# A change to a kernel

A Trainium2 kernel in raw Bass. Each change is traced through the code before it is run; then its result is given, and at the end why.

## The inputs

From the reference program:

~~~python
D_MODEL = 1024
BATCH = 1
SEQ = 256
DEPTH = 1
RET_HEADS = 4
RET_QK_DIM = 128
RET_V_DIM = 256
RET_CHUNK = 128
ROPE_BASE = 10000.0
MOBA_HEADS = 8
MOBA_HEAD_DIM = 128
MOBA_BLOCK = 256
MOBA_TOPK = 3
MOBA_Q_CHUNK = 16
D_FF = 2816
CONV_WIDTH = 3
NORM_EPS = 1e-6
RET_QK = RET_HEADS * RET_QK_DIM
RET_V = RET_HEADS * RET_V_DIM
MOBA_W = MOBA_HEADS * MOBA_HEAD_DIM
IN_SPLITS = (RET_QK, RET_QK, RET_V, RET_V, MOBA_W, MOBA_W, MOBA_W)
D_IN = RET_QK * 2 + RET_V * 2 + MOBA_W * 3
kernel_name = "hybrid_retention_moba_convffn"
_drawn_inputs = setup_inputs
def setup_inputs(seed: int = 0) -> dict:
    key = jax.random.key(seed)
    ks = jax.random.split(key, 18)
    f32 = jnp.float32
    def nrm(k, shape, fan_in):
        return jax.random.normal(k, shape, f32) * (fan_in ** -0.5)
    def gain(k, shape):
        return 1.0 + 0.02 * jax.random.normal(k, shape, f32)
    def small(k, shape):
        return 0.02 * jax.random.normal(k, shape, f32)
    L = DEPTH
    return {
        "x": jax.random.normal(ks[0], (BATCH, SEQ, D_MODEL), f32),
        "attn_norm": gain(ks[1], (L, D_MODEL)),
        "w_in": nrm(ks[2], (L, D_MODEL, D_IN), D_MODEL),
        "ret_norm_gain": gain(ks[3], (L, RET_V)),
        "ret_norm_bias": small(ks[4], (L, RET_V)),
        "moba_q_gain": gain(ks[5], (L, MOBA_HEAD_DIM)),
        "moba_k_gain": gain(ks[6], (L, MOBA_HEAD_DIM)),
        "w_ret_o": nrm(ks[7], (L, RET_V, D_MODEL), RET_V),
        "w_moba_o": nrm(ks[8], (L, MOBA_W, D_MODEL), MOBA_W),
        "w_gate": nrm(ks[9], (L, D_MODEL, 2 * D_MODEL), D_MODEL),
        "b_gate": small(ks[10], (L, 2 * D_MODEL)),
        "w_out": nrm(ks[11], (L, D_MODEL, D_MODEL), D_MODEL),
        "ffn_norm": gain(ks[12], (L, D_MODEL)),
        "w_up": nrm(ks[13], (L, D_MODEL, 2 * D_FF), D_MODEL),
        "conv_w": nrm(ks[14], (L, CONV_WIDTH, 2 * D_FF), CONV_WIDTH),
        "conv_b": small(ks[15], (L, 2 * D_FF)),
        "w_down": nrm(ks[16], (L, D_FF, D_MODEL), D_FF),
    }
def setup_inputs(seed=0):
    import zlib
    import numpy as np
    out = dict(_drawn_inputs(seed))
    spreads = {}
    factors = {'attn_norm': 3.532,
     'ret_norm_gain': 8.0,
     'ret_norm_bias': 8.0,
     'moba_q_gain': 8.0,
     'moba_k_gain': 8.0,
     'b_gate': 8.0,
     'ffn_norm': 12.365,
     'conv_b': 12.013}
    for name, (base, spread) in spreads.items():
        noise = np.random.default_rng([zlib.crc32(name.encode()), seed]).standard_normal(out[name].shape)
        drawn = base * np.exp(spread * noise) if base else spread * noise
        out[name] = __import__('jax').numpy.asarray(drawn.astype(out[name].dtype))
    for name, factor in factors.items():
        out[name] = (out[name] * factor).astype(out[name].dtype)
    return out
~~~

## The kernel

This version passes the check below. Parts that the changes do not touch are left out, as marked.

~~~python
import math
import numpy as np
import concourse.bass as bass
from concourse import mybir
from contextlib import ExitStack
P = 128
SEQ, D = 256, 1024
NT = SEQ // P
KT = D // P
RET_HEADS, RET_QK, RET_V = 4, 128, 256
MOBA_HEADS, HEAD = 8, 128
D_FF = 2816
# ... lines 13 to 19 left out
DOWN_HALVES = D_FF // P // 2
WARM_UP = 7
X_PIECES = ((0, 1), (1, 2), (2, 4), (4, 8))
# ... lines 23 to 29 stand in the diff
GATES = (GATE_R0, GATE_M0, GATE_R1, GATE_M1)
DOWN_FIRST_HALF = 2 * (UP0 + UP_BLOCKS)
OUT_PIECES = ((0, 0, 512), (0, 512, 1024), (1, 0, 512), (1, 512, 768), (1, 768, 1024))
# ... lines 33 to 42 left out
def hybrid_layer(nc, x, x_chan0, x_chan1, x_chan2, x_chan3, weights, gate_bias_in, cols, ident_in, mask_in, rotary_in, decay_in, out):
# ... lines 44 to 50 left out
    with ExitStack() as ctx:
        def sb(name, shape, dt=f32):
            return ctx.enter_context(nc.sbuf_tensor(name, shape, dt))
        def sem(name):
            return ctx.enter_context(nc.semaphore(name))
        raw = [sb(f"w_raw{r}", [P, HALF_ELEMS]) for r in range(SLOTS)]
        inv_x = sb("inv_x", [P, 2])
        h_hi = sb("h_hi", [P, KT, SEQ], f32r)
        h_lo = sb("h_lo", [P, KT, SEQ], f32r)
# ... lines 60 to 78 left out
        area = sb("area", [P, 8192])
        x_head = sb("xs", [P, 2 * KT + 2048])
        w_pair = [w_pair0, w_pair1, w_pair2, w_pair3]
        xs, gain_col = x_head[:, 2 * KT:], x_head[:, 0:KT]
# ... lines 83 to 86 left out
        rotary = area[:, 0:512]
        cos_row, sin_row = (rotary.rearrange("p (t w c) -> p t w c", t=NT, w=2)[:, :, w] for w in range(2))
        rot_tok = [ys[:, 1024 * q:1024 * q + 1024].rearrange("p (t d) -> p t d", t=NT) for q in range(2)]
        rot_sine = [area[:, 2048 + 1024 * q:3072 + 1024 * q].rearrange("p (t d) -> p t d", t=NT) for q in range(2)]
        rot_planes = [[xs[:, 1024 * q + 512 * t:1024 * q + 512 * t + 512].bitcast(u16) for t in range(NT)] for q in range(2)]
        rot_turned = [[ys[:, 1024 * q + 512 * t:1024 * q + 512 * t + 512].bitcast(u16) for t in range(NT)] for q in range(2)]
        decay = area[:, 512:2048]
        ret_t = area[:, 0:2048].rearrange("p (k s) -> p k s", k=KT)
        qr_t = area[:, 2048:3072].rearrange("p (h s) -> p h s", h=RET_HEADS)
        kr_t = area[:, 3072:4096].rearrange("p (h s) -> p h s", h=RET_HEADS)
        v_r = [part[:, KT:2 * KT, :].rearrange("p (t h) d -> p t h d", t=NT) for part in (a_hi, a_lo)]
        ret_p = [part[:, 0:6, :].rearrange("p k s -> p (k s)").rearrange("p (h s) -> p h s", h=RET_HEADS)
                 for part in (a_hi, a_lo)]
        qm_t = area[:, 2048:4096].rearrange("p (h s) -> p h s", h=MOBA_HEADS)
        km_t = area[:, 4096:6144].rearrange("p (h s) -> p h s", h=MOBA_HEADS)
        g_t = area[:, 6144:8192].rearrange("p (k s) -> p k s", k=KT)
        v_m = area[:, 6144:8192].rearrange("p (g t d) -> p g t d", g=2, t=NT)
        probs_t = area[:, 2048:5120].rearrange("p (h s) -> p h s", h=MOBA_HEADS)
        PAD = 2
        u_in = area[:, 0:2 * 4 * (PAD + SEQ)].rearrange("p (b m s) -> p b m s", b=2, m=4)
        conv = area[:, 2064:2064 + 2048].rearrange("p (b m s) -> p b m s", b=2, m=4)
        xg_hi, xg_lo = h_hi, h_lo
        square_out = a_hi[:, 2 * KT:2 * KT + 4, :].rearrange("p k s -> p (k s)")
        square_out2 = a_lo[:, 2 * KT:2 * KT + 4, :].rearrange("p k s -> p (k s)")
        discard = a_hi[:, 2 * KT:2 * KT + 4, :].rearrange("p k (i c) -> p (k i) c", c=P)
        prod = conv[:, :, 2:4, :]
        x_tok = xs[:, :].rearrange("p (t d) -> p t d", t=NT)
        x_t = xs[:, :].rearrange("p (k s) -> p k s", k=KT)
# ... lines 115 to 119 left out
        summed_ret = [part.rearrange("p (t d) -> p t d", t=NT) for part in (area[:, 0:1024], ys[:, 0:1024])]
        summed_moba = area[:, 1024:2048].rearrange("p (t d) -> p t d", t=NT)
        gate_dst = {GATE_R0: summed_ret[0], GATE_R1: summed_ret[1], GATE_M0: summed_moba, GATE_M1: summed_moba}
        gate_bias = {GATE_R0: xs[:, 1536:2048], GATE_R1: xs[:, 1536:2048], GATE_M0: ys[:, 1536:2048], GATE_M1: ys[:, 1536:2048]}
        merged_planes = [area[:, 2048 + 512 * t:2560 + 512 * t].bitcast(u16) for t in range(NT)]
        merged_turned = [area[:, 3072 + 512 * t:3584 + 512 * t].bitcast(u16) for t in range(NT)]
        merged = area[:, 4096:5120].rearrange("p (k s) -> p k s", k=4)
        merged_late = area[:, 5120:5632].rearrange("p (k s) -> p k s", k=4)
        m_hi, m_lo = a_hi[:, 0:KT, :], a_lo[:, 0:KT, :]
# ... lines 129 to 139 left out
        PAIR = 2 * 3 * P
# ... lines 141 to 153 left out
        bank = [ctx.enter_context(nc.psum_tensor(f"bank{i}", [P, 512], f32)) for i in range(8)]
# ... lines 155 to 165 left out
        half_used = sem("half_used")
# ... lines 167 to 177 left out
        rot_ready = sem("rot_ready")
        rot_planes_ready = sem("rot_planes_ready")
        rot_was_turned = [[sem(f"rot_was_turned{q}{t}") for t in range(NT)] for q in range(2)]
        rot_joined = sem("rot_joined")
# ... lines 182 to 247 left out
        def ubank(u):
            return bank[4 + u % 4]
        def wait_unit_read(eng, u):
            eng.wait_ge(unit_read[u % 4], u // 4 + 1)
        def wait_bank_read(eng, b, j):
# ... lines 253 to 260 stand in the diff
            first = SHIFT if moving else 0
            return [w_pair[r][:, first + HALF_ELEMS * i:first + HALF_ELEMS * i + HALF_ELEMS] for i in range(2)]
        block = ctx.enter_context(nc.Block())
        @block.sync
        def _(sp):
            def load_quarters(n, q0):
                q1 = q0 + HEAD_CUTS[n][1]
                part = weights[n, 32 * q0:32 * q1, :].rearrange("g (s c) -> (g s) c", c=512 * (q1 - q0))
                sp.dma_start(raw[n][:, 512 * q0:512 * q1], part).then_inc(head_loaded[n, q0], 16)
            def load_x_chan(c, piece):
                k0, k1 = X_PIECES[c]
                a, z = 2 * KT + SEQ * k0 if k0 else 0, 2 * KT + SEQ * k1
# ... lines 273 to 317 left out
            def turn_gates(q):
                if q == 0:
                    sp.wait_ge(unit_made, unit("ret_scores", RET_HEADS - 1) + 1)
                else:
                    sp.wait_ge(ret_p_split, RET_HEADS)
# ... lines 323 to 347 left out
            TURN_FIRST = 2 * Q_M0 + 9
            BIAS_LOADS = {TURN_FIRST + 5: 0, 2 * GATE_R0 + 6: 1, 2 * RET_O0 + 8: 2, 2 * GATE_M0 + 11: 3}
            MERGED_TURNS, LATE_TURN = 2 * MOBA_O0 + 9, 2 * MOBA_O1 + 7
            def turn_rotated(q):
                for t in range(NT):
# ... lines 353 to 359 stand in the diff
            UP_LOADS = 2 * UP0 + 4
            for n in range(2 * SLOTS, UP_LOADS):
                sp.wait_ge(lo_ready, n - SLOTS + 1)
                sp.dma_start(raw[n % SLOTS][:, :], weights[n]).then_inc(raw_loaded[n % SLOTS], 16)
                if n in ROT_TURNS:
                    turn_rotated(ROT_TURNS[n])
# ... lines 366 to 403 left out
        def _(pool):
# ... lines 405 to 412 left out
            def split_words(q):
                for t in range(NT):
                    wait_bank_read(pool, Q_M0 + q, t)
# ... lines 416 to 430 left out
            for q in range(2):
                for t in range(NT):
                    pool.wait_ge(rot_ready, 2 * q + t + 1)
                    nc.gpsimd.tensor_copy(rot_planes[q][t].rearrange("p (w c) -> p w c", w=2),
                                          rot_tok[q][:, t].bitcast(u16).rearrange("p (c w) -> p w c", w=2))\
                        .then_inc(rot_planes_ready, 1)
            for q in range(2):
                for t in range(NT):
                    wait_bank_read(pool, G_R0 + q, t)
# ... lines 440 to 444 left out
            def split_ret(t):
                wait_unit_read(pool, unit("ret_out", RET_HEADS - 1))
# ... lines 447 to 461 left out
            for g in range(2):
                for j in range(2):
# ... lines 464 to 468 left out
                    part = (ys if g else xs)[:, PAIR * j:PAIR * j + PAIR]
# ... lines 470 to 474 left out
            for (k0, k1), piece in zip(X_PIECES, (x_chan0[:, 2 * KT:2 * KT + SEQ], x_chan1, x_chan2, x_chan3)):
# ... lines 476 to 504 left out
                    .then_inc(x_planes_ready, 1)
        @block.tensor
# ... lines 507 to 513 stand in the diff
                if u >= 4:
                    wait_unit_read(pe, u - 4)
                return ubank(u)
            def token_half(out_banks, n, tiles, first, last, s=(h_hi, h_lo)):
                hi, lo = (w.rearrange("p (k c) -> p k c", k=4) for w in w_parts(n))
                for kk, t in [(kk, t) for kk in range(4) for t in range(NT)]:
                    k = tiles[kk]
                    s_hi, s_lo = (part[:, k, P * t:P * t + P] for part in s)
                    o = out_banks[t][:, :]
                    mm(o, s_hi, hi[:, kk, :], start=(first and kk == 0), stop=False)
# ... lines 524 to 548 stand in the diff
                for h in range(2):
                    n = 2 * b + h
                    pe.wait_ge(lo_ready, n + 1)
                    if h == 0:
                        wait_bank_free(b)
                    token_half([block_bank(b, t) for t in range(NT)], n, range(4 * h, 4 * h + 4), h == 0, h == 1, s)\
                        .then_inc(half_used, 1)
                    if h == 0 and between:
                        between()
            def one_tile(o, n, t, h, s):
                hi, lo = (w.rearrange("p (k c) -> p k c", k=4) for w in w_parts(n))
                for kk in range(4):
                    k = 4 * h + kk
                    s_hi, s_lo = (part[:, k, P * t:P * t + P] for part in s)
                    mm(o, s_hi, hi[:, kk, :], start=(k == 0), stop=False)
                    mm(o, s_hi, lo[:, kk, :], start=False, stop=False)
                    ins = mm(o, s_lo, hi[:, kk, :], start=False, stop=(k == KT - 1))
                return ins
            def channel_half(banks, n, slot, r_hi, r_lo, h, first_bank_done=None):
                hi, lo = (w.rearrange("p (k c) -> p k c", k=4) for w in w_parts(n, slot))
                for m in range(4):
                    o = banks[m // 2][:, SEQ * (m % 2):SEQ * (m % 2) + SEQ]
                    for kk in range(4):
                        k = 4 * h + kk
                        s_hi, s_lo = hi[:, kk, P * m:P * m + P], lo[:, kk, P * m:P * m + P]
                        mm(o, s_hi, r_hi[:, k, :], start=(k == 0 and m % 2 == 0), stop=False)
                        mm(o, s_hi, r_lo[:, k, :], start=False, stop=False)
                        ins = mm(o, s_lo, r_hi[:, k, :], start=False, stop=(k == KT - 1 and m % 2 == 1))
# ... lines 577 to 588 left out
            def keep_warm(count):
                for _ in range(count):
                    ins = mm(bank[7][:, :].rearrange("p (b c) -> p b c", b=4), zeros, zeros_4, start=True, stop=True)
                return ins
            keep_warm(WARM_UP).then_inc(warm_done, 1)
# ... lines 594 to 600 stand in the diff
                    mm(o[:, SEQ:SEQ + P], kr_t[:, h, P:SEQ], qr_t[:, h, P:SEQ], start=False, stop=True)\
                        .then_inc(unit_made, 1)
            def split_product(o, stationary, moving, start, stop):
                (s_hi, s_lo), (m_hi, m_lo) = stationary, moving
                mm(o, s_hi, m_hi, start=start, stop=False)
                mm(o, s_hi, m_lo, start=False, stop=False)
                return mm(o, s_lo, m_hi, start=False, stop=stop)
            def tail_ret_out():
                wait_bank_read(pe, V_R0, 1)
                wait_bank_read(pe, V_R1, 1)
                for h in range(RET_HEADS):
                    pe.wait_ge(ret_p_split, h + 1)
                    o = start_unit("ret_out", h)
                    v0, v1 = ([part[:, t, h, :] for part in v_r] for t in range(NT))
                    p0, p1, p2 = ([part[:, h, P * c:P * c + P] for part in ret_p] for c in range(3))
                    split_product(o[:, 0:RET_V], p0, v0, True, False)
                    split_product(o[:, RET_V:2 * RET_V], p1, v0, False, False)
                    split_product(o[:, RET_V:2 * RET_V], p2, v1, False, True).then_inc(unit_made, 1)
            def tail_scores(g):
                for j in range(4):
                    h = 4 * g + j
                    if j == 0:
                        pe.wait_ge(heads_joined, 2 * JOIN_ORDER.index(g) + 2)
                        pe.wait_ge(keys_scaled, 2 * g + 2)
                    o = start_unit(f"scores{g}", j)
                    mm(o[:, 0:P], qm_t[:, h, 0:P], km_t[:, h, 0:P], start=True, stop=False)
                    mm(o[:, P:P + SEQ], qm_t[:, h, P:SEQ], km_t[:, h, :], start=False, stop=True)\
                        .then_inc(unit_made, 1)
            def tail_moba_out(g):
                pe.wait_ge(pairs_joined, 2 * g + 2)
                if g == 0:
                    wait_bank_read(pe, V_M0, 1)
                    wait_bank_read(pe, V_M1, 1)
                for j in range(2):
                    o = start_unit(f"moba_out{g}", j)
                    for i in range(2):
                        h = 4 * g + 2 * j + i
                        v0, v1 = (v_m[:, g, t, HEAD * (h % 4):HEAD * (h % 4) + HEAD] for t in range(NT))
                        mm(o[:, SEQ * i:SEQ * i + SEQ], v0, probs_t[:, h, 0:SEQ], start=(i == 0), stop=False)
                        ins = mm(o[:, SEQ * i + P:SEQ * i + SEQ], v1, probs_t[:, h, SEQ:SEQ + P],
# ... lines 641 to 653 stand in the diff
            token_block(V_M0)
            token_block(V_M1)
            tail_scores(0)
            token_block(GATE_R0)
            tail_scores(1)
            pe.wait_ge(ret_split, 4)
            token_block(RET_O0, (a_hi, a_lo))
            token_block(GATE_M0)
            token_block(GATE_R1, between=lambda: tail_moba_out(0))
            token_block(RET_O1, (a_hi, a_lo), between=lambda: tail_moba_out(1))
            wait_unit_read(pe, unit("moba_out1", 1))
            token_block(MOBA_O0, (a_hi[:, KT:2 * KT], a_lo[:, KT:2 * KT]))
            token_block(GATE_M1)
            wait_bank_free(MOBA_O1)
            for t in range(NT):
                for h in range(2):
                    n = 2 * MOBA_O1 + h
                    pe.wait_ge(lo_ready, n + 1)
                    ins = one_tile(block_bank(MOBA_O1, t)[:, :], n, t, h, [part[:, KT:2 * KT, :] for part in (a_hi, a_lo)])
                    if t == 1:
                        ins.then_inc(half_used, 1)
                    elif h == 1:
                        ins.then_inc(late_tile_summed, 1)
            for q in range(4):
# ... lines 678 to 686 left out
                channel_half(banks, n, n % SLOTS, m_hi, m_lo, h, out_summed if h else None).then_inc(half_used, 1)
# ... lines 688 to 697 left out
            for h in range(2):
# ... lines 699 to 701 left out
                for t in range(NT):
# ... lines 703 to 705 left out
                    if t == 1:
                        ins.then_inc(half_used, 1)
# ... lines 708 to 710 left out
            def up_tile(n, slot, jj, free, t, h):
# ... lines 712 to 715 left out
                hi, lo = (w.rearrange("p (k c) -> p k c", k=4) for w in w_parts(n, slot))
# ... lines 717 to 723 left out
                if t == 1:
                    ins.then_inc(half_used, 1)
# ... lines 726 to 734 left out
            for j in range(DOWN_HALVES):
# ... lines 736 to 738 left out
                hi, lo = (w.rearrange("p (k n c) -> p k n c", k=2, n=2) for w in w_parts(n))
                last = j == DOWN_HALVES - 1
                if last:
                    for t, first, end in OUT_PIECES:
# ... lines 743 to 748 left out
                        for kk in range(2):
                            s_hi, s_lo = (a[:, 2 * j + kk, P * t:P * t + P] for a in (a_hi, a_lo))
                            mm(o, s_hi, hi[:, kk, c, c0:c1], start=(alone and kk == 0), stop=False)
                            mm(o, s_hi, lo[:, kk, c, c0:c1], start=False, stop=False)
                            ins = mm(o, s_lo, hi[:, kk, c, c0:c1], start=False, stop=(kk == 1))
                        ins.then_inc(piece_summed, 1)
                    break
                for kk, t in [(kk, t) for kk in range(2) for t in range(NT)]:
                    k = 2 * j + kk
                    s_hi, s_lo = (a[:, k, P * t:P * t + P] for a in (a_hi, a_lo))
                    for c in range(2):
                        mm(bank[4 + 2 * t + c][:, :], s_hi, hi[:, kk, c, :], start=(k == 0), stop=False)
                        mm(bank[4 + 2 * t + c][:, :], s_hi, lo[:, kk, c, :], start=False, stop=False)
                    for c in range(2):
                        ins = mm(bank[4 + 2 * t + c][:, :], s_lo, hi[:, kk, c, :], start=False,
                                 stop=(c == 1 and t == 1 and kk == 1 and j == DOWN_HALVES - 2))
                ins.then_inc(half_used, 1)
        @block.scalar
        def _(act):
            A = nc.scalar.activation
            nc.scalar.preload_act_table(ACT.Square)
            def split(n, r=None, count=None):
                r = n % SLOTS if r is None else r
                act.wait_ge(raw_loaded[r], 16 * (n // SLOTS + 1) if count is None else count)
                if not isinstance(n, int) or n >= SLOTS:
                    act.wait_ge(half_used, n - (SLOTS - 1))
                A(w_parts(n, r)[0], raw[r][:, :], ACT.Copy).then_inc(hi_ready, 1)
            def split_quarter(n, q):
# ... lines 777 to 779 left out
                A(w_parts(n)[0][:, c], raw[n][:, c], ACT.Copy).then_inc(piece_hi, 1)
            def xg_high(k):
                A(xg_hi[:, k, :], x_t[:, k, :], ACT.Identity, scale=gain_col[:, k:k + 1]).then_inc(xg_hi_ready, 1)
            for c, (k0, k1) in enumerate(X_PIECES):
# ... lines 784 to 790 stand in the diff
                            act.wait_ge(x_loaded[t], 16)
                            A(scratch, y_tok[:, t, :], ACT.Square, accum_out=ss_x[:, t:t + 1]).then_inc(sums_x[t], 1)
            def copy_block(b, dst):
                for t in range(NT):
                    act.wait_ge(half_used, 2 * b + 2)
# ... lines 796 to 805 stand in the diff
                    wait_unit_read(act, unit("ret_scores", h))
                    A(ret_p[0][:, h, :], ret_probs[:, h, :], ACT.Copy).then_inc(ret_p_hi_ready, 1)
            def join_words(dst, turned):
                return A(dst.bitcast(u16).rearrange("p h (s w) -> p w h s", w=2), turned, ACT.Copy)
# ... lines 810 to 816 stand in the diff
                for t in range(NT):
                    act.wait_ge(heads_joined, 2 * JOIN_ORDER.index(2 + g) + t + 1)
                    part = km_t[:, 4 * g:4 * g + 4, P * t:P * t + P]
                    A(part, part, ACT.Identity, scale=col[:, COL_K_GAIN:COL_K_GAIN + 1]).then_inc(keys_scaled, 1)
            def silu_gates(b):
                act.wait_ge(half_used, 2 * b + 2)
                for t in range(NT):
                    A(gate_tok[b - G_R0][:, t], block_bank(b, t)[:, :], ACT.Silu, scale=inv_x[:, t:t + 1]).then_inc(bank_read[b % 2], 1)
            def square_heads(b):
                act.wait_ge(half_used, 2 * b + 2)
                if b > Q_M0:
                    act.wait_ge(sums_qk, 2 * (b - Q_M0))
                for t in range(NT):
                    for h in range(4):
                        ins = A(discard[:, 4 * t + h, :], block_bank(b, t)[:, HEAD * h:HEAD * h + HEAD], ACT.Square,
                                scale=inv_x[:, t:t + 1],
                                accum_out=ss_qk[:, b - Q_M0, 4 * t + h:4 * t + h + 1])
                    ins.then_inc(sums_qk, 1)
            def sigmoid_gates(b):
                for t in range(NT):
                    wait_bank_read(act, b, t)
                    A(gate_dst[b][:, t], gate_dst[b][:, t], ACT.Sigmoid).then_inc(gates_ready, 1)
            def ret_join():
                for t in range(NT):
                    act.wait_ge(ret_turned_done[t], 32)
                for t in range(NT):
                    join_words(ret_t[:, :, P * t:P * t + P],
                               ret_turned[t].rearrange("p (w k s) -> p w k s", w=2, s=P)).then_inc(ret_joined, 1)
            def ret_scale():
                act.wait_ge(ret_joined, NT)
                for k in range(KT):
# ... lines 848 to 852 left out
            def ret_high(g):
                for j in range(2 * g, 2 * g + 2):
                    act.wait_ge(ret_gated, j + 1)
                    A(a_hi[:, 2 * j:2 * j + 2, :], ret_t[:, 2 * j:2 * j + 2, :], ACT.Copy).then_inc(ret_hi_ready, 1)
# ... lines 857 to 871 left out
            def merged_join(i):
                act.wait_ge(merged_was_turned[i], 16)
                dst = merged[:, :, P * i:P * i + P] if i < 2 else merged_late
                join_words(dst, merged_turned[i % 2].rearrange("p (w k s) -> p w k s", w=2, s=P)).then_inc(merged_joined, 1)
            def merged_first_high():
                act.wait_ge(merged_joined, NT)
                A(m_hi[:, 0:4, :], merged, ACT.Copy).then_inc(merged_hi_ready, 1)
            def merged_late_high(t):
                if t == 0:
                    act.wait_ge(merged_joined, 3)
                    part = merged_late
                else:
                    u = unit("merged_t1", 0)
                    act.wait_ge(unit_made, u + 1)
                    part = ubank(u)[:, :].rearrange("p (k s) -> p k s", k=4)
                A(m_hi[:, 4:8, P * t:P * t + P], part, ACT.Copy).then_inc(merged_hi_ready, 1)
            def h2_high(i):
                wait_bank_read(act, OUT0 + i // 2, i % 2)
                for k in (2 * i, 2 * i + 1):
                    A(h_hi[:, k, :], x_t[:, k, :], ACT.Identity, scale=col[:, COL_GAIN2 + k:COL_GAIN2 + k + 1])\
# ... lines 892 to 894 left out
                A(squares[:, i].rearrange("p (k s) -> p k s", k=2), x_t[:, 2 * i:2 * i + 2, :], ACT.Square)\
                    .then_inc(squares_ready, 1)
            def up_tok_read(b, t):
                if t == 0:
                    act.wait_ge(up_summed, b + 1)
                else:
                    act.wait_ge(half_used, 2 * (UP0 + b) + 2)
                if b:
                    act.wait_ge(up_planes_ready, 2 * (b - 1) + t + 1)
                else:
                    act.wait_ge(inv_x2_ready, 1)
# ... lines 906 to 920 stand in the diff
            }
            for b in range(OUT0):
# ... lines 923 to 926 left out
                if b == GATE_M1:
                    sigmoid_gates(GATE_M1)
# ... lines 929 to 936 stand in the diff
                    ret_scale()
                if b == V_M0:
                    copy_block(V_M0, lambda t: v_m[:, 0, t, :])
# ... lines 940 to 952 left out
            def up_join(b):
                if b >= 2:
                    act.wait_ge(prod_ready, b - 1)
                for t in range(NT):
                    act.wait_ge(up_was_turned[b % 2][t], 16 * (b // 2 + 1))
                    A(u_in[:, b % 2, :, PAD + P * t:PAD + P * t + P].bitcast(u16).rearrange("p m (s w) -> p w m s", w=2),
                      up_turned[b % 2][t].rearrange("p (w m s) -> p w m s", w=2, m=4), ACT.Copy).then_inc(up_in_ready, 1)
            def up_scale(b):
# ... lines 961 to 963 left out
                for j in range(2):
                    for m in (2 * j, 2 * j + 1):
                        c = COL_CONV + 16 * b + 4 * m
                        ins = A(conv[:, b % 2, m, :], u_in[:, b % 2, m, PAD:PAD + SEQ], ACT.Identity,
                                scale=col[:, c + 2:c + 3], bias=col[:, c + 3:c + 4])
                    ins.then_inc(up_scaled, 1)
            def up_silu(b):
                act.wait_ge(conv_gate_done, b + 1)
                A(conv[:, b % 2, 0:2, :], conv[:, b % 2, 0:2, :], ACT.Silu).then_inc(silu_done, 1)
            def up_high(b):
                act.wait_ge(prod_ready, b + 1)
                A(a_hi[:, 2 * b:2 * b + 2, :], prod[:, b % 2, :, :], ACT.Copy).then_inc(a_hi_ready, 1)
# ... lines 976 to 995 left out
            for g in range(4):
                act.wait_ge(x_was_turned[g], 16)
                for t in range(NT):
                    A(x_tok[:, t, SEQ * g:SEQ * g + SEQ].bitcast(u16).rearrange("p (k s w) -> p w k s", k=2, w=2),
# ... lines 1000 to 1002 left out
        def _(dve):
            tt = nc.vector.tensor_tensor
            ts = nc.vector.tensor_scalar
            stt = nc.vector.scalar_tensor_tensor
# ... lines 1007 to 1011 left out
            def split(n, r=None):
                r = n % SLOTS if r is None else r
                dve.wait_ge(hi_ready, n - 3)
                hi, lo = w_parts(n, r)
                tt(lo, raw[r][:, :], hi.bitcast(f32), ALU.subtract).then_inc(lo_ready, 1)
            def split_quarter(n, q):
                dve.wait_ge(piece_hi, 2 * (4 * (n // 2) + q) + n % 2 + 1)
                c = slice(512 * q, 512 * q + 512)
                hi, lo = w_parts(n)
                tt(lo[:, c], raw[n][:, c], hi[:, c].bitcast(f32), ALU.subtract)\
                    .then_inc(piece_lo if q < 3 else lo_ready, 1)
            def xg_low(k):
                dve.wait_ge(xg_hi_ready, k + 1)
                stt(out=xg_lo[:, k, :], in0=x_t[:, k, :], scalar=gain_col[:, k:k + 1], in1=xg_hi[:, k, :].bitcast(f32),
                    op0=ALU.mult, op1=ALU.subtract).then_inc(xg_lo_ready, 1)
            for c, (k0, k1) in enumerate(X_PIECES):
# ... lines 1028 to 1047 stand in the diff
                        op0=ALU.mult, op1=ALU.mult)
                    stt(out=sine[:, :, half:RET_QK], in0=ps[:, :, 0:half], scalar=inv,
                        in1=spread(sin_row[:, t, half:RET_QK]), op0=ALU.mult, op1=ALU.mult).then_inc(bank_read[b % 2], 1)
                    wait_bank_read(dve, b, t)
                    tt(dst, dst, sine, ALU.add).then_inc(rot_ready, 1)
            def decays():
                dve.wait_ge(tables_loaded, 48)
                for h in range(RET_HEADS):
                    u = unit("ret_scores", h)
                    dve.wait_ge(unit_made, u + 1)
                    tt(ret_probs[:, h, :], ubank(u)[:, 0:3 * P], decay[:, 3 * P * h:3 * P * h + 3 * P], ALU.mult)\
                        .then_inc(unit_read[u % 4], 1)
            def ret_probs_low():
                for h in range(RET_HEADS):
                    dve.wait_ge(ret_p_hi_ready, h + 1)
                    tt(ret_p[1][:, h, :], ret_probs[:, h, :], ret_p[0][:, h, :].bitcast(f32), ALU.subtract)\
                        .then_inc(ret_p_split, 1)
            def ret_values_low(b):
# ... lines 1066 to 1072 stand in the diff
                for h in range(RET_HEADS):
                    dve.wait_ge(unit_made, unit("ret_out", h) + 1)
                    for t in range(NT):
# ... lines 1076 to 1082 left out
            def group_norm():
                dve.wait_ge(gn_rstd_ready, 1)
                for h in range(RET_HEADS):
                    u = unit("ret_out", h)
                    for t in range(NT):
                        i = 2 * h + t
                        ins = ts(y_tok[:, t, RET_V * h:RET_V * h + RET_V], ubank(u)[:, RET_V * t:RET_V * t + RET_V],
                                 gn_mv[:, i, 0:1], gn_rstd[:, i:i + 1], ALU.subtract, ALU.mult)
                    ins.then_inc(unit_read[u % 4], 1)
            def qk_norm(b):
                q = b - Q_M0
                dve.wait_ge(inv_qk_ready, q + 1)
                if q == 1:
                    dve.wait_ge(gates_joined, 4)
                elif q >= 2:
                    dve.wait_ge(planes_ready, 2 * (q - 2) + 2)
                for t in range(NT):
                    stt(out=qn[:, q % 2, t].rearrange("p (h d) -> p h d", h=4),
                        in0=block_bank(b, t)[:, :].rearrange("p (h d) -> p h d", h=4), scalar=inv_x[:, t:t + 1],
                        in1=inv_qk[:, q, 4 * t:4 * t + 4].unsqueeze(2).broadcast_to([P, 4, HEAD]),
                        op0=ALU.mult, op1=ALU.mult).then_inc(bank_read[b % 2], 1)
            def join_heads(q):
                if q:
                    dve.wait_ge(heads_joined, 2 * JOIN_ORDER.index(q))
# ... lines 1107 to 1114 left out
            def join_gates(q):
                for t in range(NT):
                    dve.wait_ge(gate_was_turned[q][t], 16)
                for t in range(NT):
                    dst = g_t[:, 4 * q:4 * q + 4, P * t:P * t + P]
                    nc.vector.tensor_copy(dst.bitcast(u16).rearrange("p m (s w) -> p w m s", w=2), gate_turned[q][:, t])\
                        .then_inc(gates_joined, 1)
# ... lines 1122 to 1175 left out
            def add_gate_bias(b):
                dve.wait_ge(gate_bias_loaded[GATES.index(b)], 16)
                dve.wait_ge(half_used, 2 * b + 2)
# ... lines 1179 to 1185 left out
            def gate_ret(b):
                c = 0 if b == RET_O0 else 1
                dve.wait_ge(half_used, 2 * b + 2)
                dve.wait_ge(gates_ready, 2 * GATES.index((GATE_R0, GATE_R1)[c]) + 2)
# ... lines 1190 to 1193 left out
            def gate_moba(b, t):
# ... lines 1195 to 1197 left out
                else:
                    dve.wait_ge(half_used, 2 * b + 2)
                dve.wait_ge(gates_ready, 2 * GATES.index((GATE_M0, GATE_M1)[c]) + 2)
                tt(summed_moba[:, t], block_bank(b, t)[:, :], summed_moba[:, t], ALU.mult).then_inc(bank_read[b % 2], 1)
# ... lines 1202 to 1206 left out
            def merged_late_low(t):
                u = unit("merged_t1", 0)
                dve.wait_ge(merged_hi_ready, t + 2)
                part = ubank(u)[:, :].rearrange("p (k s) -> p k s", k=4) if t else merged_late
                done_sem = unit_read[u % 4] if t else merged_split
                tt(m_lo[:, 4:8, P * t:P * t + P], part, m_hi[:, 4:8, P * t:P * t + P].bitcast(f32), ALU.subtract)\
                    .then_inc(done_sem, 1)
            def residual(i):
# ... lines 1215 to 1217 left out
                else:
                    dve.wait_ge(half_used, 2 * OUT0 + 3 + c)
# ... lines 1220 to 1222 left out
                tt(x_t[:, k, :], block_bank(OUT0 + c, j)[:, :].rearrange("p (k s) -> p k s", k=2), x_t[:, k, :], ALU.add)\
                    .then_inc(bank_read[c], 1)
            def h2_low(i):
                for k in (2 * i, 2 * i + 1):
                    dve.wait_ge(h2_hi_ready, k + 1)
                    stt(out=h_lo[:, k, :], in0=x_t[:, k, :], scalar=col[:, COL_GAIN2 + k:COL_GAIN2 + k + 1],
# ... lines 1229 to 1233 left out
                tt(square_sum[:, 0:SEQ], square_sum[:, 0:SEQ], square_sum[:, SEQ:2 * SEQ], ALU.add).then_inc(square_sum_ready, 1)
            def mean_square():
                u = unit("norm_sums", 0)
# ... lines 1237 to 1245 stand in the diff
                GATE_R1: lambda: (attn_low(0), add_gate_bias(GATE_R1)),
                RET_O1: lambda: (attn_low(1), gate_ret(RET_O1)),
                MOBA_O0: lambda: (gate_moba(MOBA_O0, 0), gate_moba(MOBA_O0, 1)),
# ... lines 1249 to 1255 stand in the diff
            }
            for b in range(OUT0):
                first.get(b, lambda: None)()
# ... lines 1259 to 1264 stand in the diff
                    merged_first_low()
                if b == V_M0:
                    join_heads(3)
# ... lines 1268 to 1324 left out
            dve.wait_ge(half_used, HALVES - 1)
            tt(x_tok[:, 1, 512:D], bank[7][:, :], x_tok[:, 1, 512:D], ALU.add).then_inc(last_columns_added, 1)
            dve.wait_ge(last_columns_added, 1)
            for q, (t, c0, c1) in enumerate(OUT_PIECES):
                dve.wait_ge(piece_summed, q + 1)
                total = bank[4 + 2 * t + c0 // 512][:, :] if c1 - c0 == 512 else bank[c0 // 256 - 2][:, 0:256]
                tt(y_tok[:, t, c0:c1], total, x_tok[:, t, c0:c1], ALU.add).then_inc(out_ready, 1)
def _block_halves(w, columns):
    m = w[:, columns].reshape(2, 4, P, BLOCK_COLS).transpose(0, 2, 1, 3)
    return [m[0].reshape(P, HALF_ELEMS), m[1].reshape(P, HALF_ELEMS)]
def _columns(v):
    return v.reshape(-1, P).T
# ... lines 1337 to 1345 stand in the diff
        halves += _block_halves(w, cut[i])
    o0, o1 = (_block_halves(w_out, cut[i]) for i in range(2))
    halves += [o0[0], o1[0], o0[1], o1[1]]
    for j in range(UP_BLOCKS):
        c = np.r_[UP_COLS * j:UP_COLS * (j + 1), D_FF + UP_COLS * j:D_FF + UP_COLS * (j + 1)]
        halves += _block_halves(w_up, c)
    down = w_down.reshape(DOWN_HALVES, 2, P, D).transpose(0, 2, 1, 3).reshape(DOWN_HALVES, P, HALF_ELEMS)
    for n, quarters in enumerate(HEAD_CUTS):
        cuts = [512 * q for q in quarters]
        halves[n] = np.concatenate([halves[n][:, a:z].ravel() for a, z in zip(cuts, cuts[1:])]).reshape(P, HALF_ELEMS)
    return np.ascontiguousarray(np.concatenate([np.stack(halves), down]))
def _tables():
    half = RET_QK // 2
    inv_freq = np.power(np.float32(10000.0), -np.arange(half, dtype=np.float32) / np.float32(half))
    ang = (np.arange(SEQ, dtype=np.float32)[:, None] * inv_freq[None, :].astype(np.float32)).astype(np.float64)
    cos, sin = np.cos(ang), np.sin(ang)
    rotary = np.concatenate([cos, cos, -sin, sin], 1).reshape(NT, P, 4 * half).transpose(1, 0, 2)
    rotary = rotary.reshape(P, -1).astype(np.float32)
    key, query = np.arange(P)[:, None], np.arange(SEQ)[None, :]
    decay = np.zeros((P, RET_HEADS, 3 * P))
    for h in range(RET_HEADS):
# ... lines 1367 to 1369 left out
    decay = (decay * RET_QK ** -0.5).reshape(P, -1).astype(np.float32)
    mask = np.zeros((P, 2 * P), np.float32)
    mask[:, P:] = np.where(np.arange(P)[None, :] <= np.arange(P)[:, None], 0.0, MASKED)
    return rotary, decay, mask, np.eye(P, dtype=np.float32)
def kernel(x, attn_norm, w_in, ret_norm_gain, ret_norm_bias, moba_q_gain, moba_k_gain, w_ret_o, w_moba_o,
# ... lines 1375 to 1402 left out
~~~

## The check

Each version is built for the chip and then run in the instruction-level simulator with its race detector on. The run must end, and the outputs must be finite and agree with the reference within bounds. A version can fail by a data race, a semaphore race, a deadlock, NaN or inf, wrong values, a read of memory that it has not written, or a refusal by the build. The simulator fills memory that was never written with NaN and refuses most reads of bytes that still belong to an earlier tile.

## Change 1, to the kernel above

~~~diff
--- before.py
+++ after.py
@@ -23,7 +23,7 @@
 HEAD_CUTS = ((0, 1, 2, 3, 4), (0, 1, 2, 3, 4), (0, 2, 4), (0, 2, 4))
 QK_SCALE = 1.0 / math.sqrt(HEAD)
 MASKED = -3.0e38
-(V_R0, V_R1, Q_R, K_R, G_R0, G_R1, Q_M0, Q_M1, K_M0, K_M1, V_M0, V_M1,
+(Q_R, K_R, V_R0, V_R1, G_R0, G_R1, Q_M0, Q_M1, K_M0, K_M1, V_M0, V_M1,
  GATE_R0, RET_O0, GATE_M0, GATE_R1, RET_O1, MOBA_O0, GATE_M1, MOBA_O1,
  OUT0, OUT1, UP0) = range(23)
 CHANNEL_BLOCKS = (OUT0, OUT1)
@@ -253,8 +253,8 @@
             eng.wait_ge(bank_read[b % 2], 2 * (b // 2) + j + 1)
         def block_bank(b, j):
             return bank[2 * (b % 2) + j]
-        def value_bank(b, t):
-            return (bank[6 + t] if b == V_R0 else block_bank(b, t))[:, :]
+        def first_bank(b, t):
+            return (bank[6 + t] if b == Q_R else block_bank(b, t))[:, :]
         def w_parts(n, r=None):
             r = n % SLOTS if r is None else r
             moving = not isinstance(n, int) or n // 2 not in CHANNEL_BLOCKS
@@ -353,7 +353,7 @@
                     sp.wait_ge(rot_planes_ready, 2 * q + t + 1)
                     sp.dma_start(rot_turned[q][t].rearrange("p (b s) -> p b s", s=P), rot_planes[q][t], transpose=True)\
                         .then_inc(rot_was_turned[q][t], 16)
-            ROT_TURNS = {2 * Q_R + 8: 0, 2 * K_R + 8: 1}
+            ROT_TURNS = {2 * V_R0 + 6: 0, 2 * V_R0 + 7: 1}
             GATE_TURNS = {2 * G_R0 + 9: 0, 2 * G_R1 + 8: 1}
             RET_TURNS = {TURN_FIRST: 0, TURN_FIRST + 1: 1}
             HEAD_TURNS = {TURN_FIRST + 2: 0, TURN_FIRST + 3: 1, TURN_FIRST + 4: 2, TURN_FIRST + 5: 3}
@@ -507,7 +507,7 @@
         def _(pe):
             mm = nc.tensor.matmul
             def wait_bank_free(b):
-                if b > Q_R:
+                if b > V_R0:
                     wait_bank_read(pe, b - 2, 1)
             def start_unit(name, j):
                 u = unit(name, j)
@@ -524,25 +524,25 @@
                     mm(o, s_hi, lo[:, kk, :], start=False, stop=False)
                     ins = mm(o, s_lo, hi[:, kk, :], start=False, stop=(last and kk == 3))
                 return ins
-            def value_products(k):
-                for b in (V_R0, V_R1):
+            def first_products(k):
+                for b in (Q_R, K_R):
                     n, kk = 2 * (k // 4) + b, k % 4
                     hi, lo = (w[:, 512 * kk:512 * kk + 512] for w in w_parts(n))
-                    if b == V_R0:
+                    if b == Q_R:
                         pe.wait_ge(xg_hi_ready, k + 1)
                     pe.wait_ge(piece_hi, 2 * k + b + 1)
                     for t in range(NT):
-                        mm(value_bank(b, t), xg_hi[:, k, P * t:P * t + P], hi, start=(k == 0), stop=False)
-                    if b == V_R0:
+                        mm(first_bank(b, t), xg_hi[:, k, P * t:P * t + P], hi, start=(k == 0), stop=False)
+                    if b == Q_R:
                         pe.wait_ge(xg_lo_ready, k + 1)
                     for t in range(NT):
-                        mm(value_bank(b, t), xg_lo[:, k, P * t:P * t + P], hi, start=False, stop=False)
+                        mm(first_bank(b, t), xg_lo[:, k, P * t:P * t + P], hi, start=False, stop=False)
                     if kk < 3:
                         pe.wait_ge(piece_lo, 2 * (3 * (k // 4) + kk) + b + 1)
                     else:
                         pe.wait_ge(lo_ready, n + 1)
                     for t in range(NT):
-                        ins = mm(value_bank(b, t), xg_hi[:, k, P * t:P * t + P], lo, start=False, stop=(k == KT - 1))
+                        ins = mm(first_bank(b, t), xg_hi[:, k, P * t:P * t + P], lo, start=False, stop=(k == KT - 1))
                     if kk == 3:
                         ins.then_inc(half_used, 1)
             def token_block(b, s=(h_hi, h_lo), between=None):
@@ -594,7 +594,7 @@
             def tail_ret_scores():
                 for h in range(RET_HEADS):
                     if h == 0:
-                        wait_bank_read(pe, V_R0, 1)
+                        wait_bank_read(pe, Q_R, 1)
                         pe.wait_ge(rot_joined, 2 * NT)
                     o = start_unit("ret_scores", h)
                     mm(o[:, 0:SEQ], kr_t[:, h, 0:P], qr_t[:, h, :], start=True, stop=False)
@@ -641,13 +641,14 @@
                                  start=False, stop=(i == 1))
                     ins.then_inc(unit_made, 1)
             for k in range(KT):
-                value_products(k)
-            token_block(Q_R)
-            token_block(K_R)
+                first_products(k)
+            token_block(V_R0)
+            token_block(V_R1)
             token_block(G_R0)
+            tail_ret_scores()
             token_block(G_R1)
-            tail_ret_scores()
-            token_block(Q_M0, between=tail_ret_out)
+            tail_ret_out()
+            token_block(Q_M0)
             token_block(Q_M1)
             token_block(K_M0)
             token_block(K_M1)
@@ -784,7 +785,7 @@
                 act.wait_ge(x_chan_loaded[c], 16)
                 for k in range(k0, k1):
                     xg_high(k)
-                    for b in (V_R0, V_R1):
+                    for b in (Q_R, K_R):
                         split_quarter(2 * (k // 4) + b, k % 4)
                     if k == 5:
                         for t, scratch in enumerate((square_out, square_out2)):
@@ -796,10 +797,10 @@
                     A(dst(t), block_bank(b, t)[:, :], ACT.Identity, scale=inv_x[:, t:t + 1]).then_inc(bank_read[b % 2], 1)
             def ret_values_high(b):
                 for t in range(NT):
-                    act.wait_ge(half_used, b + 3)
+                    act.wait_ge(half_used, 2 * b + 2)
                     act.wait_ge(inv_x_ready, t + 1)
                     h = 2 * (b - V_R0)
-                    A(v_r[0][:, t, h:h + 2, :], value_bank(b, t).rearrange("p (h d) -> p h d", h=2), ACT.Identity,
+                    A(v_r[0][:, t, h:h + 2, :], block_bank(b, t)[:, :].rearrange("p (h d) -> p h d", h=2), ACT.Identity,
                       scale=inv_x[:, t:t + 1]).then_inc(v_hi_ready, 1)
             def ret_probs_high():
                 for h in range(RET_HEADS):
@@ -810,7 +811,7 @@
             def rot_join(q):
                 for t in range(NT):
                     act.wait_ge(rot_was_turned[q][t], 16)
-                    join_words((qr_t, kr_t)[q][:, :, P * t:P * t + P],
+                    join_words((kr_t, qr_t)[q][:, :, P * t:P * t + P],
                                rot_turned[q][t].rearrange("p (w h s) -> p w h s", w=2, s=P)).then_inc(rot_joined, 1)
             def scale_keys(g):
                 act.wait_ge(gains_ready, 1)
@@ -906,15 +907,15 @@
                 A(y_tok[:, t, 0:512], block_bank(UP0 + b, t)[:, :], ACT.Identity, scale=inv_x2[:, t:t + 1])\
                     .then_inc(bank_read[b % 2], 1)
             first = {
-                V_R1: lambda: (ret_values_high(V_R0), ret_values_high(V_R1)),
-                G_R0: lambda: silu_gates(G_R0), G_R1: lambda: (silu_gates(G_R1), ret_probs_high()),
+                V_R0: lambda: ret_values_high(V_R0), V_R1: lambda: ret_values_high(V_R1),
+                G_R0: lambda: silu_gates(G_R0), G_R1: lambda: silu_gates(G_R1), Q_M0: lambda: square_heads(Q_M0),
                 Q_M1: lambda: square_heads(Q_M1), K_M0: lambda: square_heads(K_M0),
                 K_M1: lambda: square_heads(K_M1),
                 V_M1: lambda: copy_block(V_M1, lambda t: v_m[:, 1, t, :]),
                 GATE_R0: lambda: exps(1), GATE_R1: lambda: attn_read(0), RET_O1: lambda: attn_read(1),
             }
             second = {
-                Q_M0: lambda: square_heads(Q_M0),
+                G_R0: ret_probs_high,
                 V_M0: lambda: (ret_high(0), ret_high(1)), V_M1: lambda: (scale_keys(1), exps(0)),
                 GATE_R0: lambda: sigmoid_gates(GATE_R0), GATE_M0: lambda: sigmoid_gates(GATE_M0),
                 GATE_R1: lambda: sigmoid_gates(GATE_R1),
@@ -929,8 +930,8 @@
                     merged_join(0)
                     merged_join(1)
                     merged_first_high()
-                if b in (K_R, G_R0):
-                    rot_join(b - K_R)
+                if b in (V_R0, V_R1):
+                    rot_join(b - V_R0)
                 if b == K_M0:
                     ret_join()
                 if b == K_M1:
@@ -1028,20 +1029,20 @@
                 dve.wait_ge(x_chan_loaded[c], 16)
                 for k in range(k0, k1):
                     xg_low(k)
-                    for b in (V_R0, V_R1):
-                        if (k, b) == (4, V_R1):
+                    for b in (Q_R, K_R):
+                        if (k, b) == (4, K_R):
                             dve.wait_ge(warm_done, 1)
                         split_quarter(2 * (k // 4) + b, k % 4)
             def rotate(b):
-                q, half = b - Q_R, RET_QK // 2
-                dve.wait_ge(half_used, 2 * b + 2)
+                q, half = (K_R, Q_R).index(b), RET_QK // 2
+                dve.wait_ge(half_used, b + 3)
                 dve.wait_ge(inv_x_ready, NT)
                 dve.wait_ge(rotary_loaded, 16)
                 def spread(row):
                     return row.unsqueeze(1).broadcast_to([P, RET_HEADS, row.shape[1]])
                 for t in range(NT):
                     ps, dst, sine = (part.rearrange("p (h d) -> p h d", h=RET_HEADS)
-                                     for part in (block_bank(b, t)[:, :], rot_tok[q][:, t], rot_sine[q][:, t]))
+                                     for part in (first_bank(b, t), rot_tok[q][:, t], rot_sine[q][:, t]))
                     inv = inv_x[:, t:t + 1]
                     stt(out=dst, in0=ps, scalar=inv, in1=spread(cos_row[:, t]), op0=ALU.mult, op1=ALU.mult)
                     stt(out=sine[:, :, 0:half], in0=ps[:, :, half:RET_QK], scalar=inv, in1=spread(sin_row[:, t, 0:half]),
@@ -1066,7 +1067,7 @@
                 for t in range(NT):
                     dve.wait_ge(v_hi_ready, 2 * (b - V_R0) + t + 1)
                     h = 2 * (b - V_R0)
-                    stt(out=v_r[1][:, t, h:h + 2, :], in0=value_bank(b, t).rearrange("p (h d) -> p h d", h=2),
+                    stt(out=v_r[1][:, t, h:h + 2, :], in0=block_bank(b, t)[:, :].rearrange("p (h d) -> p h d", h=2),
                         scalar=inv_x[:, t:t + 1], in1=v_r[0][:, t, h:h + 2, :].bitcast(f32),
                         op0=ALU.mult, op1=ALU.subtract).then_inc(bank_read[b % 2], 1)
             def group_stats():
@@ -1237,9 +1238,8 @@
                 dve.wait_ge(unit_made, u + 1)
                 ts(inv_x2[:, :], ubank(u)[:, 0:NT], 1.0 / D, EPS, ALU.mult, ALU.add).then_inc(unit_read[u % 4], 1)
             first = {
-                V_R1: lambda: (ret_values_low(V_R0), ret_values_low(V_R1)),
-                Q_R: lambda: rotate(Q_R), K_R: lambda: rotate(K_R), G_R1: lambda: (decays(), ret_probs_low()),
-                Q_M0: group_stats,
+                K_R: lambda: rotate(K_R), V_R0: lambda: (rotate(Q_R), ret_values_low(V_R0)),
+                V_R1: lambda: ret_values_low(V_R1), G_R0: decays, G_R1: group_stats,
                 K_M1: lambda: join_heads(0), V_M0: lambda: (ret_gate(0), ret_gate(1)),
                 V_M1: lambda: masked_max(0), GATE_R0: lambda: (add_gate_bias(GATE_R0), masked_max(1)),
                 RET_O0: lambda: gate_ret(RET_O0), GATE_M0: lambda: add_gate_bias(GATE_M0),
@@ -1249,7 +1249,8 @@
                 MOBA_O1: lambda: (gate_moba(MOBA_O1, 0), gate_moba(MOBA_O1, 1)),
             }
             second = {
-                Q_M0: lambda: (group_norm(), qk_norm(Q_M0), join_gates(0), join_gates(1)), Q_M1: lambda: qk_norm(Q_M1), K_M0: lambda: qk_norm(K_M0),
+                G_R0: ret_probs_low, G_R1: group_norm,
+                Q_M0: lambda: qk_norm(Q_M0), Q_M1: lambda: qk_norm(Q_M1), K_M0: lambda: qk_norm(K_M0),
                 K_M1: lambda: qk_norm(K_M1), V_M0: lambda: join_heads(2),
                 V_M1: lambda: normalise_probs(0), GATE_R0: lambda: normalise_probs(1),
                 GATE_M1: lambda: add_gate_bias(GATE_M1),
@@ -1259,6 +1260,9 @@
                 split(2 * b + 4)
                 second.get(b, lambda: None)()
                 split(2 * b + 5)
+                if b == G_R1:
+                    join_gates(0)
+                    join_gates(1)
                 if b in (RET_O0, GATE_M0):
                     join_pairs(b - RET_O0)
                 if b == GATE_M1:
@@ -1337,9 +1341,9 @@
 def _pack_weights(w_in, w_gate, w_ret_o, w_moba_o, w_out, w_up, w_down):
     halves = []
     cut = [slice(BLOCK_COLS * i, BLOCK_COLS * (i + 1)) for i in range(12)]
-    v0, v1 = (_block_halves(w_in, cut[i]) for i in (2, 3))
-    halves += [v0[0], v1[0], v0[1], v1[1]]
-    for i in (0, 1, *range(4, 12)):
+    q, k = (_block_halves(w_in, cut[i]) for i in (0, 1))
+    halves += [q[0], k[0], q[1], k[1]]
+    for i in range(2, 12):
         halves += _block_halves(w_in, cut[i])
     for w, i in ((w_gate, 0), (w_ret_o, 0), (w_gate, 2), (w_gate, 1), (w_ret_o, 1), (w_moba_o, 0), (w_gate, 3),
                  (w_moba_o, 1)):
~~~

### Trace

1. Hunks in order.
- Block numbers: Q_R=0, K_R=1, V_R0=2, V_R1=3; the rest keep their numbers.
- `first_bank`: Q_R uses banks 6 and 7, K_R uses banks 2 and 3.
- `ROT_TURNS`: {10: 0, 11: 1}.
- `wait_bank_free`: only b > 2 waits.
- `first_products`: Q_R and K_R are now the head blocks.
- `tail_ret_scores` waits on Q_R's bank read. It moves to just after G_R0, and `tail_ret_out` to just after G_R1.
- ACT head loop: pieces of blocks 0 and 1.
- `ret_values_high`: waits half_used 2b+2, reads block_bank.
- `rot_join`: q=0 now writes `kr_t`, q=1 writes `qr_t`.
- ACT tables: values at V_R0 and V_R1, `ret_probs_high` at G_R0, Q_M0 squares in `first`. `rot_join` runs in iterations 2 and 3.
- DVE head loop, `rotate` (q=0 is K, q=1 is Q; waits half_used b+3), `ret_values_low`, tables, `join_gates` after G_R1.
- `_pack_weights`: q and k interleaved first.

2. Packing. `n = 2 * (k // 4) + b` gives half 0 = q[0], 1 = k[0], 2 = q[1], 3 = k[1], which is the list order. Next come columns 2..11 in block order V_R0..V_M1. The weights agree.

3. Banks of the first blocks. Warm-up and Q_R share bank 7 on the PE, whose matmuls complete in program order. V_R0 (b=2) uses banks 0 and 1, untouched by the head, so no wait is needed. V_R1 (b=3) uses banks 2 and 3 and waits bank_read[1] >= 2, which K_R's two rotate tiles supply. G_R0 (b=4) waits bank_read[0] >= 4: two from Q_R and two from V_R0. Both pairs are raised on DVE in that order by `V_R0: lambda: (rotate(Q_R), ret_values_low(V_R0))`. ACT's increments for G_R0 need half_used 10, hence follow those four. The counts hold.

4. `rotate`'s half_used wait. The head increments half_used for n=0,1,2,3 in order. Q_R's last half is n=2, count 3 = b+3; K_R's is n=3, count 4. For values, V_R0's halves are 4 and 5, count 6 = 2*2+2. These are right.

5. Slots. `w_pair` has four entries indexed by `n % SLOTS`, so SLOTS is 4. In DVE iteration 0, split 4 and 5 run. Iteration 1 runs rotate(K_R), split 6, split 7. Iteration 2 runs rotate(Q_R), ret_values_low(V_R0), split 8, split 9.

6. Do the turns find their data? Load 10 waits lo_ready >= 7, met by split 6. Turn 0 then waits rot_planes_ready 1 and 2, fed by the pool from rot_ready 1 and 2, which are the K tiles. Turn 1 follows load 11 (lo_ready >= 8, split 7) and needs rot_ready 3 and 4 from rotate(Q_R), itself gated by half_used 3. No cycle arises.

7. Does the swapped destination meet a live buffer? `qr_t` is area 2048:3072 and `kr_t` is area 3072:4096. `rot_sine[q]` is `area[:, 2048 + 1024 * q:3072 + 1024 * q]`, so `rot_sine[1]` is area 3072:4096, the same columns as `kr_t`. Before, rot_join(0) wrote `qr_t`, which lay over the finished scratch of q=0. Now rot_join(0) writes `kr_t`, over the scratch of q=1, and q=1 is Q_R, rotated second.

8. What could order rot_join(0) after rotate(Q_R)? The chain back from the join is: rot_was_turned[0][t] >= 16; SP's turn after rot_planes_ready t+1; pool after rot_ready t+1; rotate(K_R) on DVE. SP also waited lo_ready >= 7, which is split 6. Both points precede rotate(Q_R) on DVE.

9. ACT's other waits by iteration 2. `ret_values_high(V_R0)` needs half_used 6 and inv_x_ready. Half_used 6 needs PE halves 4 and 5, hence lo_ready 5 and 6, from iteration 0; V_R0 has no bank wait. Split 8 needs half_used 5 and load 8 (lo_ready 5). Split 9 needs half_used 6 and load 9 (lo_ready 6). None reaches rotate(Q_R). Four short lines of the ACT loop are left out; the printed functions carry no such wait.

10. What could order the opposite way, rotate(Q_R) after the join? It waits half_used 3, inv_x_ready, rotary_loaded and its own bank_read; split 7 before it waits hi_ready 4. No rot_joined wait exists on this path. So ACT's u16 writes of 3072:4096 and DVE's writes `sine[:, :, 0:half]`, `sine[:, :, half:RET_QK]` and read `tt(dst, dst, sine, ALU.add)` are unordered. Engines run in parallel and synchronise only through semaphores. For t=0, the join writes token columns 0..127 of each head in `kr_t`, i.e. 3072..3199 of head 0, while rotate t=0 covers 3072..3583: real byte overlap.

11. Does the other join conflict? rot_join(1) writes `qr_t` over rot_sine[0], last read by rotate(K_R) before rot_ready 2. Turn 1 follows that transitively, so this half is clean.

12. xs and ys reuse. `rot_planes` lie in xs; rotate(K_R) follows every xg_low on DVE, and half_used 4 implies every xg_high. `rot_tok` overwrites ys only after inv_x_ready NT, which rests on the squares; the producer of inv_x_ready is left out. `group_norm` writes ys after ret_out, which follows scores, which follow rot_joined 4.

13. Score and gate order. `tail_ret_scores` needs rot_joined 4 from ACT iterations 2 and 3; G_R0 needs lo_ready 10 from DVE iteration 2. DVE `decays` at iteration 4 finds the scores coming. ACT split 12 needs half_used 9, already given by G_R0's first half. `tail_ret_out` takes units 4..7 after decays freed 0..3, then waits ret_p_split, which iteration 4 supplies. `join_gates` follows split 15 with lo_ready 16; gate turns sit at loads 17 and 18, needing 14 and 15, plus unit_made and ret_p_split already on their way. qk_norm q=1 then has gates_joined 4. No deadlock is seen.

14. Weighing. Banks, counts, packing and order close. One fault stands: K's join writes `kr_t` while Q's rotation may still use `rot_sine[1]`, the same bytes, with no semaphore between in either direction. Should the schedule overlap, values would also go wrong, but the unordered pair exists on every schedule and comes early. A race report is the forecast.

Verdict before the run: it fails with a data race (chance of passing: 10 in 100).

### Result

The version failed with a data race.

~~~text
RaceCondition: Single-core race (core 0)
WRITE(area) without proper synchronization with prior op READ(area) which is DVE instruction #40, but this WRITE is only synchronized with DVE instructions through #35.
Prior Instruction I-3200 : DVE TensorTensor wait:S[bank_read0]>=1 out=[dt.float32@ys_set+1024:[[2048, 128], [1, 512]]] in=[dt.float32@ys_set+1024:[[2048, 128], [1, 512]], dt.float32@area_set+3072:[[8192, 128], [1, 512]]] op=AluOpType.add  update:S[rot_ready]++1
Current Instruction I-2499 : ACT Activation wait:S[rot_was_turned00]>=16 out=[dt.uint16@area_set+6144:[[16384, 128], [1, 2], [512, 4], [2, 128]]] in=[dt.uint16@ys_set:[[4096, 128], [1, 1024]], 0, 1, 0] func=ActivationFunctionType.Copy  update:S[rot_joined]++1
~~~

## Trying a fix

Step 10 found it: DVE I-3200, update rot_ready, reads rot_sine[1] at float column 3072; ACT I-2499, waiting on rot_was_turned00, writes u16 column 6144, the same bytes, synchronized only through DVE #35. The join needs Q's rotation finished: rot_ready at 2 * NT.

~~~diff
--- before.py
+++ after.py
@@ -810,4 +810,5 @@
                 return A(dst.bitcast(u16).rearrange("p h (s w) -> p w h s", w=2), turned, ACT.Copy)
             def rot_join(q):
+                act.wait_ge(rot_ready, 2 * NT)
                 for t in range(NT):
                     act.wait_ge(rot_was_turned[q][t], 16)
~~~

The fourth rot_ready increment sits on the last DVE add of rotate(Q_R), so both joins now follow every use of both scratches. That rotation follows split 7 and needs nothing from ACT's iteration 2, so no cycle shows. The count is reached exactly by two tiles of two blocks. What remains is a second fault behind the first, likely in left-out lines for gn_rstd, the gates or the reuse of xs and ys. Chance of passing: 77 in 100.

The patched version passed the check.

The pass bears out the cause; the patched version was not run on a chip. The wait cures the fault: join 0 at t=0 writes all heads, so it meets both tiles of Q's sine scratch, and four `rot_ready` increments cover both. It gives up overlap between join 0 and `rotate(Q_R)`. Join 1 gains nothing beyond that. Moving turn 0 to load 12 (`lo_ready` >= 9, split 8) would order the pair too, if unseen ACT lines allow it.

## Why change 1 failed

The deciding rule, from the Trainium skill's architecture page, is that engines run in parallel and only semaphores order them. Before the change each join wrote over its own block's sine scratch. Its turn followed a load that waited for a split placed after that block's rotation on DVE: `lo_ready` >= 9 for Q, >= 11 for K. After it, K's join writes over Q's sine scratch, and turn 0 waits only for `lo_ready` >= 7, a split placed before `rotate(Q_R)` on DVE. A chip could therefore lose sine values before the add (not run).

The trace in hindsight. The forecast of the trace was right. Steps 7 and 8 decided it, and step 10 named the very add and the overlap. Recounting finds one slip, without effect on the verdict: step 13 has `tail_ret_out` take its unit and then wait for `ret_p_split`, but the code waits `pe.wait_ge(ret_p_split, h + 1)` before `start_unit("ret_out", h)`. Step 9 left open whether an unseen line of the ACT loop orders the pair; the message settles that none does. Step 12 rests on the unprinted producer of `inv_x_ready`, and step 13's "units 4..7" on the unprinted `unit`; the race report does not test either. The trace named no second fault, and the check of the patched version showed none.

To carry over. When a change reorders blocks, swaps destinations or moves a transfer, recompute which scratch each destination overlays, and follow the writer's semaphore chain to the last use of that scratch, over all its tiles.
